# A change to a kernel

A Trainium2 kernel in raw Bass. Each change is traced through the code before it is run; then its result is given, and at the end why.

## The inputs

From the reference program:

~~~python
D_MODEL = 1024
BATCH = 1
SEQ = 1024
DEPTH = 1
CHUNK = 64
Q_BLOCK = 128
HEAD_DIM = 64
N_HEADS_A = 8
N_HEADS_B = 8
IDX_HEADS = 8
IDX_DIM = 64
TOPK_MAX = 256
ROPE_DIM = HEAD_DIM // 4
ROPE_THETA = 500000.0
N_GROUPS = 4
EXPERTS_PER_GROUP = 8
N_EXPERTS = N_GROUPS * EXPERTS_PER_GROUP
TOPK_IN_GROUP = 2
D_EXPERT = 512
EXPERT_BLOCK = 128
RMS_EPS = 1e-6
NEG_INF = -1e30
ATTN_SCALE = HEAD_DIM ** -0.5
IDX_SCALE = IDX_DIM ** -0.5
W_IN_SPLITS = (N_HEADS_A * HEAD_DIM, HEAD_DIM, HEAD_DIM, IDX_HEADS * IDX_DIM, IDX_DIM, IDX_HEADS,
               N_HEADS_B * HEAD_DIM, N_HEADS_B * HEAD_DIM, N_HEADS_B * HEAD_DIM, N_HEADS_B,
               D_MODEL, D_MODEL)
W_IN_COLS = sum(W_IN_SPLITS)
kernel_name = 'hybrid_dsa_fox_hiermoe_adaln_block'
_drawn_inputs = setup_inputs
def setup_inputs(seed: int = 0) -> dict:
    key = jax.random.key(seed)
    ks = jax.random.split(key, 24)
    L, D = DEPTH, D_MODEL
    def nrm(k, shape, scale):
        return jax.random.normal(k, shape, jnp.float32) * scale
    x = nrm(ks[0], (BATCH, SEQ, D), 1.0)
    c = nrm(ks[1], (BATCH, D), 1.0)
    start = jax.random.randint(ks[2], (BATCH, 1), 0, 64, dtype=jnp.int32) * CHUNK
    positions = (start + jnp.arange(SEQ, dtype=jnp.int32)[None, :]).astype(jnp.int32)
    return {
        'x': x,
        'c': c,
        'positions': positions,
        'w_mod': nrm(ks[3], (L, D, 6 * D), D ** -0.5),
        'b_mod': nrm(ks[4], (L, 6 * D), 0.02),
        'g_mix': 1.0 + nrm(ks[5], (L, D), 0.02),
        'w_in': nrm(ks[6], (L, D, W_IN_COLS), D ** -0.5),
        'b_forget': 2.0 + nrm(ks[7], (L, N_HEADS_B), 0.5),
        'w_out_a': nrm(ks[8], (L, N_HEADS_A * HEAD_DIM, D), (N_HEADS_A * HEAD_DIM) ** -0.5),
        'w_out_b': nrm(ks[9], (L, N_HEADS_B * HEAD_DIM, D), (N_HEADS_B * HEAD_DIM) ** -0.5),
        'w_out': nrm(ks[10], (L, D, D), D ** -0.5),
        'g_ffn': 1.0 + nrm(ks[11], (L, D), 0.02),
        'w_group': nrm(ks[12], (L, D, N_GROUPS), D ** -0.5),
        'b_group': nrm(ks[13], (L, N_GROUPS), 0.01),
        'w_router': nrm(ks[14], (L, D, N_EXPERTS), D ** -0.5),
        'b_router': nrm(ks[15], (L, N_EXPERTS), 0.01),
        'w_e_gate': nrm(ks[16], (L, N_EXPERTS, D, D_EXPERT), D ** -0.5),
        'w_e_up': nrm(ks[17], (L, N_EXPERTS, D, D_EXPERT), D ** -0.5),
        'w_e_down': nrm(ks[18], (L, N_EXPERTS, D_EXPERT, D), D_EXPERT ** -0.5),
        'g_final': 1.0 + nrm(ks[19], (D,), 0.02),
    }
def setup_inputs(seed=0):
    import zlib
    import numpy as np
    out = dict(_drawn_inputs(seed))
    spreads = {}
    factors = {'b_group': 6.754, 'b_router': 4.293, 'g_final': 2.839}
    for name, (base, spread) in spreads.items():
        noise = np.random.default_rng([zlib.crc32(name.encode()), seed]).standard_normal(out[name].shape)
        drawn = base * np.exp(spread * noise) if base else spread * noise
        out[name] = __import__('jax').numpy.asarray(drawn.astype(out[name].dtype))
    for name, factor in factors.items():
        out[name] = (out[name] * factor).astype(out[name].dtype)
    return out
~~~

## The kernel

This version passes the check below. Parts that the changes do not touch are left out, as marked.

~~~python
from contextlib import ExitStack
import numpy as np
import concourse.bass as bass
from concourse import mybir
F32 = mybir.dt.float32
F32R = mybir.dt.float32r
BF16 = mybir.dt.bfloat16
F16 = mybir.dt.float16
I32 = mybir.dt.int32
ALU = mybir.AluOpType
ACT = mybir.ActivationFunctionType
AX = mybir.AxisListType
ds = bass.ds
P = 128
D = 1024
S = 1024
KT = D // P
TT = S // P
HD = 64
NH = 8
# ... lines 21 to 38 left out
BLOCKS = (S * NSEL // TB + NE + AHEAD - 1) // AHEAD * AHEAD
RUN = S // TB
MORE = 5
ROWS = BLOCKS + AHEAD
# ... lines 43 to 45 left out
U = 1024
C_QA, C_KA, C_VA, C_QI, C_KI, C_WI = 0, 512, 576, 640, 1152, 1216
C_QB, C_KB, C_VB, C_F, C_GA, C_GB = 1224, 1736, 2248, 2760, 2768, 3792
P_KI, P_WI, P_F, P_KA, P_VA, P_N = 0, 64, 72, 80, 144, 208
W_KA, W_QI, W_KI, W_F, W_N = 0, 128, 640, 712, 720
# ... lines 51 to 58 left out
LEAD = 3
# ... lines 60 to 66 stand in the diff
O_ORDER = [(1, 0), (1, 1), (1, 2), (1, 3), (0, 0), (0, 1), (0, 2), (0, 3)]
# ... lines 68 to 77 left out
SLOTS = KT + 8
SLOT_COLS = [(C_GA + m * P, C_GB + m * P) for m in range(KT)]
SLOT_COLS += [(C_QA + 2 * k * P, C_QA + (2 * k + 1) * P) for k in range(2)]
SLOT_COLS += [(C_QB + p * P, C_KB + p * P) for p in range(PAIRS)]
# ... lines 82 to 90 stand in the diff
GROUP_AT = [0]
# ... lines 92 to 95 left out
class Tally:
    def __init__(self, sem):
        self.sem, self.n, self.i, self.per, self.n0 = sem, 0, None, 0, 0
    def up(self, ins, by=1):
# ... lines 100 to 102 left out
    def now(self):
        return self.n if self.i is None else self.i * self.per + self.n
# ... lines 105 to 110 left out
def build(nc, x, c, positions, w_mod, b_mod, g_mix, w_in, b_forget, w_out_a, w_out_b, w_out, g_ffn,
          w_group, b_group, w_router, b_router, w_e_gate, w_e_up, w_e_down, g_final, out):
    w_in_v = w_in[0].rearrange("(t p) n -> p t n", p=P)
    w_mod_v = w_mod[0].rearrange("(t p) n -> p t n", p=P)
    x_v = x[0].rearrange("(t p) d -> t p d", p=P)
# ... lines 116 to 122 left out
    with ExitStack() as ctx:
        def sb(name, shape, dt=F32):
            return ctx.enter_context(nc.sbuf_tensor(name, shape, dt))
        def sem(name):
            return ctx.enter_context(nc.semaphore(name))
        ident = sb("ident", [P, P])
        upper = sb("upper", [P, P])
        ones = sb("ones", [P, P])
# ... lines 131 to 144 left out
        def at(u, n, shape=None):
            a = arena[:, int(u * U):int(u * U) + n]
            if shape is not None:
                names = " ".join(f"a{k}" for k in range(len(shape)))
                a = a.rearrange(f"p ({names}) -> p {names}", **{f"a{k}": s for k, s in enumerate(shape)})
            return a
# ... lines 151 to 159 left out
        ps = ctx.enter_context(nc.psum_tensor("ps", [P, 8, 512], F32))
# ... lines 161 to 168 left out
        sil = sm(KT)
        bg = sm(24)
        bmod, gmix = bg[:, 0:16], bg[:, 16:24]
        a1 = sm(KT)
        sh1 = sm(KT)
        ssq = sm(TT)
        rstd = sm(TT)
        wi = sm(TT * NH, [TT, NH])
# ... lines 177 to 180 left out
        h_lo4, h_hi4 = ([fr(u + 4 * half, 4 * U, [4, KT, P]) for half in range(2)] for u in (0, 16))
        h_lo, h_hi = ([h4[t // 4][:, t % 4] for t in range(TT)] for h4 in (h_lo4, h_hi4))
# ... lines 183 to 194 stand in the diff
        qiT = at(24, 4 * U, [4, S])
        kT = at(28, 2 * U, [2, S])
        va = at(50.5, 512, [TT, HD])
        relu = [at(30, U), at(31, U), at(35, U)]
        qtm = [at(32, 512, [NH, HD]), at(32.5, 512, [NH, HD])]
        ktm = [at(33, 256, [2, P]), at(33.5, 256, [2, P])]
# ... lines 201 to 210 left out
        pos = sm(TT)
# ... lines 212 to 234 left out
        bias = [[at(u, U) for u in s] for s in ((34, 35), (0, 1))]
# ... lines 236 to 286 left out
        ib, iq, part, trash = dsp(ROWS), dsp(P), dsp(1), dsp(1)
# ... lines 288 to 395 left out
        qa_rope = sem("qa_rope")
# ... lines 397 to 403 stand in the diff
        pool_chain = sem("pool_chain")
        dve_chain = sem("dve_chain")
        silu_e = sem("silu_e")
        sil_ok = sem("sil_ok")
        p_in = sem("p_in")
        mrow_ps = sem("mrow_ps")
        mrow_ok = sem("mrow_ok")
# ... lines 411 to 414 left out
        acc_ok = sem("acc_ok")
        modp_ok = sem("modp_ok")
        mod1_ok = sem("mod1_ok")
        xt_ps = sem("xt_ps")
        xt_act = sem("xt_act")
        xt_dve = sem("xt_dve")
        ang_ok = sem("ang_ok")
        sin_ok = sem("sin_ok")
        ip_ps = sem("ip_ps")
        q_copied = sem("q_copied")
# ... lines 425 to 427 left out
        it_copied = sem("it_copied")
# ... lines 429 to 432 left out
        cum_sb = sem("cum_sb")
# ... lines 434 to 437 left out
        N_IU = NSB * NH
        block = ctx.enter_context(nc.Block())
# ... lines 440 to 473 stand in the diff
            def bias_rows(p):
                for z in range(2):
                    sp.dma_start(bias[p % 2][z], cum_d[2 * p + z:2 * p + z + 1, :].to_broadcast([P, S])).then_inc(row_in[p % 2], 16)
            def gate_store(m, j):
                sp.dma_start(gate_d[j * KT + m], stage[j]).then_inc(gate_out[j], 16)
            for j in range(2):
# ... lines 480 to 486 stand in the diff
                sp.wait_ge(gate_ps, 4 + 2 * s)
# ... lines 488 to 504 stand in the diff
                slot_load(s + 2)
            for p, s in enumerate(QK_SLOTS):
                sp.wait_ge(raw_ps, 2 * p + 2)
                if s + 2 < SLOTS:
# ... lines 509 to 515 left out
            for j in range(4):
                sp.dma_start(acc[2 + j], mod_d[j:j + 1, :].to_broadcast([P, D])).then_inc(mod_out, 16)
            sp.dma_start(gffn, g_ffn[0:1, :].to_broadcast([P, D])).then_inc(mod_out, 16)
# ... lines 519 to 523 left out
            def gates_back(u):
                m, half = u % KT, u // KT
                for g in range(2):
                    sp.dma_start(gates[u % 4][:, g, :], gate_d[g * KT + m][:, half * 512:half * 512 + 512]).then_inc(gate_in[u % 4], 16)
            def weights_out(n):
                for k in range(2):
                    kts = slice(4 * k, 4 * k + 4)
# ... lines 531 to 604 left out
            def link(ins):
                pool.wait_ge(pool_chain, chain.up(ins))
# ... lines 607 to 704 left out
        def _(act):
            act.wait_ge(mrow_ps, 1)
            act.activation(sil, ps[:, 7, 16:16 + KT], ACT.Exp, scale=-1.0).then_inc(silu_e, 1)
            def square(t):
                act.wait_ge(x_in[t], 16)
# ... lines 710 to 735 stand in the diff
            act.wait_ge(consts, 3)
            def project_out(t):
                act.wait_ge(ip_ps, t + 1)
                if t >= 2:
# ... lines 740 to 746 stand in the diff
                act.activation(q_rows[:, 0:512 - W_QI], first[:, W_QI:512], ACT.Copy).then_inc(q_copied, 1)
# ... lines 748 to 756 stand in the diff
            def high_slot(s, j):
# ... lines 758 to 765 stand in the diff
                    n = 2 * k + z
                    e = min(a + 512, WB[B0 + n // NH])
                    act.wait_ge(rel_ps, 2 * c + z + 1)
                    if n == 2:
                        act.wait_ge(k_spread, TT)
                        act.wait_ge(rope_ok, TT)
# ... lines 772 to 785 stand in the diff
            def gate(m, j):
                k = 2 * (m - 1) + j
                act.wait_ge(gate_ps, 4 + k + 1)
# ... lines 789 to 795 stand in the diff
                if q == 0:
                    act.wait_ge(mod_out, 16)
                act.activation(atm[q].rearrange("p h d -> p (h d)"), ps[:, QA_BANKS[q % 8], 0:256], ACT.Copy).then_inc(qa_tm, 1)
            def qa_turned(r):
                act.wait_ge(qat_ps, r + 1)
                t = 2 * r % TT
                act.activation(qaT[r // 4][:, :, t * P:(t + 2) * P], ps[:, 4 + r % 2, :].rearrange("p (j m) -> p j m", j=2), ACT.Copy).then_inc(qat_ok, 1)
            def raw_out(p, j):
                k = 2 * p + j
                act.wait_ge(raw_ps, k + 1)
                act.activation(raw[p][j], ps[:, 2 * (k % 2):2 * (k % 2) + 2, :].rearrange("p a n -> p (a n)"), ACT.Copy,
                               scale=float(HD ** -0.5) if j == 1 else 1.0).then_inc(raw_ok, 1)
            def v_out(v):
                act.wait_ge(v_ps, v + 1)
                k, a = v // 4, v % 4
                act.activation(vall[:, 2 * k:2 * k + 2, 2 * a:2 * a + 2, :].rearrange("q p t n -> q t p n"),
                               ps[:, 4 + a, :].rearrange("q (t p n) -> q t p n", t=2, p=2), ACT.Copy).then_inc(v_ok, 1)
            def exps(n):
                b = UNITS[n][2]
                for z in range(2):
                    buf, u = lg[n % 4][z][:, 0:WB[b]], 2 * (n % TT) + z
                    act.wait_ge(lg_done, 2 * n + z + 1)
                    act.activation(buf, buf, ACT.Exp, bias=nmax[:, u:u + 1], scale=-1.0, accum_out=rs[:, u:u + 1]).then_inc(p_done, 1)
# ... lines 819 to 963 left out
            for t in range(TT):
                act.wait_ge(x_in[t], 48)
# ... lines 966 to 971 left out
        def _(pe):
# ... lines 973 to 1033 stand in the diff
                blk, pair = B0 + 2 * k // NH, k % PAIRS
# ... lines 1035 to 1057 stand in the diff
                return pe.matmul(out, w_l, a_h, start=False, stop=last)
            def by_tokens(s, j, kt, bank, half):
                cols = slice(kt * P, (kt + 1) * P)
                return three_products(ps[:, bank, :].rearrange("p (t n) -> p t n", t=4), slot_hi(s, j)[:, cols], slot_lo(s, j)[:, cols],
                                      h_hi4[half][:, :, kt, :], h_lo4[half][:, :, kt, :], kt == 0, kt == KT - 1)
# ... lines 1063 to 1068 left out
            def piece(g, kt):
                j, half = g // 2, g % 2
                if kt == 0:
                    pe.wait_ge(slot_rest, j + 1)
                    pe.wait_ge(h_rest, 4 * half + 4)
                    if g == 0:
                        pe.wait_ge(it_copied, 2 * TT)
# ... lines 1076 to 1080 left out
            for c in range(2, len(CHUNKS)):
                index_scores(c)
                if c in PIECE_AFTER:
                    r = PIECE_AFTER.index(c)
                    for kt in range(r % 2 * 4, r % 2 * 4 + 4):
# ... lines 1086 to 1096 stand in the diff
            def gate(m, j):
# ... lines 1098 to 1101 left out
                for kt in range(KT):
                    for half in range(2):
                        x = by_tokens(m, j, kt, 2 * (k % 3) + half, half)
                x.then_inc(gate_ps, 1)
# ... lines 1106 to 1123 stand in the diff
                    pe.wait_ge(qa_tm, q - 7)
# ... lines 1125 to 1340 left out
            def expert(e, c, i, before):
                first = 0 if before is None else pe.value_load(run_at[0:1, ds(e, 1)], min_val=1, max_val=BLOCKS)
# ... lines 1343 to 1368 left out
        def _(dve):
            chain = Tally(dve_chain)
# ... lines 1371 to 1378 stand in the diff
                for t in range(KT):
                    m = dve.scalar_tensor_tensor(a, w[:, t, :], sil[:, t:t + 1], a, ALU.mult, ALU.add)
# ... lines 1381 to 1399 stand in the diff
            def mean(t):
                dve.wait_ge(ssq_ok, t + 1)
                dve.tensor_scalar(ssq[:, t:t + 1], ssq[:, t:t + 1], 1.0 / D, EPS, ALU.mult, ALU.add).then_inc(ms_ok, 1)
            dve.wait_ge(mrow_ps, 1)
            dve.wait_ge(silu_e, 1)
# ... lines 1405 to 1439 stand in the diff
            magic = float(1.5 * 2 ** 23)
# ... lines 1441 to 1446 left out
            link(dve.scalar_tensor_tensor(angr, angk, -p2, angr, ALU.mult, ALU.add))
# ... lines 1448 to 1453 stand in the diff
                dve.tensor_tensor(h_lo[t], hT[t], h_hi[t].bitcast(F32), ALU.subtract).then_inc(h_rest, 1)
# ... lines 1455 to 1458 left out
            link(dve.tensor_tensor(cos2[:, :, 1, :], cos2[:, :, 0, :], cos2[:, :, 0, :], ALU.mult))
# ... lines 1460 to 1466 stand in the diff
                tq, tk = rt[t % 2], rk[t % 2]
# ... lines 1468 to 1471 left out
                chain.up(dve.tensor_tensor(tq[:, 0], q, cs.to_broadcast([P, NH, ROPE]), ALU.mult))
# ... lines 1473 to 1484 left out
                m.then_inc(rope_ok, 1)
# ... lines 1486 to 1495 stand in the diff
                chain.up(dve.memset(fx[:, 0, :], 0.0))
# ... lines 1497 to 1502 left out
            def running_out():
                dve.wait_ge(cum_ps, 1)
                dve.tensor_copy(cum.rearrange("p a b -> p (a b)"), ps[:, 6, 0:TT * NH]).then_inc(cum_sb, 1)
            def running_turned_out():
                dve.wait_ge(cum_ps, 2)
                cps = ps[0:NH, 6:8, :].rearrange("p a b -> p (a b)")
                dve.tensor_scalar(cumT[0:NH, :], cps, -1.0, None, ALU.mult).then_inc(cum_sb, 1)
            for n in range(N_IU):
# ... lines 1511 to 1516 left out
                else:
                    dve.wait_ge(score_ok, n)
# ... lines 1519 to 1524 stand in the diff
# ... lines 1525 to 1528 left out
            dve.wait_ge(dve_chain, chain.now())
            scb = [sc[:, MOFF[b]:MOFF[b] + WB[b]] for b in range(B0, TT)]
            def count_block(op, thr, b):
                if b >= 2:
                    dve.wait_ge(dve_chain, chain.now() - 1)
                chain.up(dve.tensor_scalar(junk[b % 2][:, 0:WB[B0 + b]], scb[b], thr(b), None, op, ALU.add,
                                           accum_out=cnt[:, b:b + 1]))
            def count(op, thr):
                for b in range(NSB):
                    count_block(op, thr, b)
                dve.wait_ge(dve_chain, chain.now())
# ... lines 1540 to 1562 left out
            root = float(HD ** -0.5)
# ... lines 1564 to 1596 left out
            def signs_back():
# ... lines 1598 to 1600 left out
                dve.wait_ge(dve_chain, chain.now())
# ... lines 1602 to 1622 left out
# ... lines 1623 to 1629 stand in the diff
                while k < len(steps) and (at_cost + steps[k][0] / 2) * sum(room.values()) <= at_room * sum(c for c, _ in steps):
# ... lines 1631 to 1634 left out
# ... lines 1635 to 1646 stand in the diff
                for step in parts[s][:early]:
                    step()
# ... lines 1649 to 1654 stand in the diff
# ... lines 1655 to 1903 left out
~~~

## The check

Each version is built for the chip and then run in the instruction-level simulator with its race detector on. The run must end, and the outputs must be finite and agree with the reference within bounds. A version can fail by a data race, a semaphore race, a deadlock, NaN or inf, wrong values, a read of memory that it has not written, or a refusal by the build. The simulator fills memory that was never written with NaN and refuses most reads of bytes that still belong to an earlier tile.

## Change 1, to the kernel above

~~~diff
--- before.py
+++ after.py
@@ -60,7 +60,9 @@
 SCORE_PAIRS = (TT - TOPK // P) * NH // 2
 CHUNKS = [(k, a) for k in range(SCORE_PAIRS) for a in range(0, (TOPK // P + 2 * k // NH + 1) * P, 512)]
 LAST_CHUNK = {k: c for c, (k, a) in enumerate(CHUNKS)}
-CHUNK_BANKS = ((0, 2), (1, 3), (4, 5))
+CHUNK_BANKS = ((4, 5), (0, 1), (2, 3))
+PARTS = 4
+EARLY_TILES = 3
 PIECE_AFTER = (4, 8, 14, 20, 25, 30, 34, 37)
 BITS = 31
 N_G = NT * KT
@@ -82,9 +84,12 @@
 SLOT_COLS += [(C_VB + 2 * k * P, C_VB + (2 * k + 1) * P) for k in range(2)]
 N_GATES = 4 + 2 * (KT - 1)
 QA_BANKS = (6, 7, 4, 5, 0, 1, 2, 3)
-MOD_ROWS = {(1, 0): (0, 1), (1, 1): (2, 3), (2, 0): (4, 5), (6, 0): (6, 7)}
-CUM_AT, CUM_TURNED_AT = 2, 4
+MOD_ROWS = {(1, 0): (0, 1), (1, 1): (2, 3), (3, 0): (4,), (4, 0): (5,), (6, 0): (6,), (6, 1): (7,)}
+MOD_AT = {2: 8, 3: 9, 4: 10, 5: 11}
+CUM_AT, CUM_TURNED_AT = 1, 4
 PT = 8
+XT_TURNED = TT // 2 + 1 + TT
+XT_DONE = XT_TURNED + 2 + 3 * (PARTS - 1)
 def key_groups(n):
     b = UNITS[n][2]
     return [range(k, min(k + 2, b + 1)) for k in range(0, b + 1, 2)]
@@ -183,12 +188,13 @@
         hT4 = [q[:].rearrange("p (t k n) -> p t k n", t=4, k=KT) for q in plain_quads]
         hT = [hT4[t // 4][:, t % 4] for t in range(TT)]
         xs = at(37, 8 * U, [TT, D])
-        mod1 = [at(u, 4 * U, [KT // 2, 1024]) for u in (16, 21, 25, 30)]
+        mod1 = [at(u, 4 * U, [KT, 512]) for u in (16, 21, 25, 30)]
         wcat = at(8, KT * W_N, [KT, W_N])
         rows_c, rows_bg, rows_f = at(14, P), at(14.125, P), at(14.375, P)
         rows_p = at(14.25, P).bitcast(I32)
         sq_out = [at(45 + z, U) for z in range(2)]
-        mrow = [at(47 + z / 2, 512) for z in range(2)]
+        mrow = at(47, 512)
+        part_sums = [at(49 + i / 2, 512) for i in range(PARTS)]
         acc = [at(49, U), at(50, U)] + [at(45 + j, U) for j in range(4)]
         mod2 = [at(37, 4 * U, [KT, 512]), at(41, 4 * U, [KT, 512])]
         mod2_last = at(24, 4 * U, [KT, 512])
@@ -397,7 +403,7 @@
         c_in = sem("c_in")
         x_in = [sem(f"x_in{t}") for t in range(TT)]
         mod_in = [sem(f"mod_in{k}") for k in range(4)]
-        wi_in = [sem(f"wi_in{k}") for k in range(2)]
+        wf_in = sem("wf_in")
         stand = sem("stand")
         consts = sem("consts")
         freq_ok = sem("freq_ok")
@@ -440,34 +446,43 @@
         @block.sync
         def _(sp):
             sp.dma_start(rows_c[0:KT, :], c.rearrange("o (t p) -> (o t) p", p=P)).then_inc(c_in, 16)
-            for t in range(TT):
+            for t in range(TT // 2):
                 sp.dma_start(xs[:, t, :], x_v[t]).then_inc(x_in[t], 16)
             sp.dma_start(rows_bg[0:16, :], b_mod[0, 0:2 * D].rearrange("(t p) -> t p", p=P)).then_inc(p_in, 16)
             sp.dma_start(rows_bg[16:24, :], g_mix[0].rearrange("(t p) -> t p", p=P)).then_inc(p_in, 16)
             sp.dma_start(rows_p[0:TT, :], positions[0].rearrange("(t p) -> t p", p=P)).then_inc(p_in, 16)
             sp.dma_start(bfb, b_forget[0:1, :].to_broadcast([P, NH])).then_inc(p_in, 16)
-            for k in range(4):
-                sp.dma_start(mod1[k], w_mod_v[:, k % 2 * 4:k % 2 * 4 + 4, k // 2 * D:(k // 2 + 1) * D]).then_inc(mod_in[k], 16)
-            for k in range(2):
-                kts = slice(4 * k, 4 * k + 4)
-                sp.dma_start(wcat[:, kts, 0:W_F], w_in_v[:, kts, C_KA:C_KA + W_F]).then_inc(wi_in[k], 16)
-            sp.dma_start(wcat[:, :, W_F:W_N], w_in_v[:, :, C_F:C_F + NH], allow_slow_non_contiguous=True).then_inc(wi_in[1], 16)
+            def mod_part(i):
+                for j in range(2):
+                    sp.dma_start(mod1[i][:, :, j * 256:(j + 1) * 256], w_mod_v[:, :, j * D + i * 256:j * D + (i + 1) * 256]).then_inc(mod_in[i], 16)
+            def wcat_part(i):
+                kts = slice(2 * i, 2 * i + 2)
+                sp.dma_start(wcat[:, kts, 0:W_F], w_in_v[:, kts, C_KA:C_KA + W_F]).then_inc(mod_in[i], 16)
+            wcat_part(0)
+            mod_part(0)
+            for t in range(TT // 2, TT):
+                sp.dma_start(xs[:, t, :], x_v[t]).then_inc(x_in[t], 16)
+            sp.dma_start(wcat[:, :, W_F:W_N], w_in_v[:, :, C_F:C_F + NH], allow_slow_non_contiguous=True).then_inc(wf_in, 16)
+            for i in range(1, PARTS):
+                wcat_part(i)
+                mod_part(i)
             def slot_load(s):
                 for j, col in enumerate(SLOT_COLS[s]):
                     sp.dma_start(slot_raw(s, j).rearrange("p (t n) -> p t n", t=KT), w_in_v[:, :, col:col + P]).then_inc(slot_in[(s - 1) % 2 if s else 2], 16)
             sp.wait_ge(xt_ps, 16)
-            sp.wait_ge(modp_ok, 1)
-            for n in range(4, 10):
+            for n in range(4, 8):
                 if n == 6:
                     slot_load(0)
-                if n == 6:
+                if n == 5:
+                    sp.wait_ge(modp_ok, 2)
+                if n == 4:
                     sp.wait_ge(consts, 4)
                     sp.dma_start(at(45, 4 * U)[0:1, :], b_mod[0:1, 2 * D:6 * D]).then_inc(c_in, 16)
                 if n >= 6:
-                    sp.wait_ge(acc_ok, n - 3)
+                    sp.wait_ge(acc_ok, n - 2)
                 sp.dma_start(mod2[n % 2], w_mod_v[:, :, n * 512:(n + 1) * 512]).then_inc(mod_in[n % 2], 16)
             for s in range(1, 3):
-                sp.wait_ge(acc_ok, 6 + s)
+                sp.wait_ge(acc_ok, 5 + s)
                 slot_load(s)
             def last_mod(n):
                 sp.dma_start(mod2_last, w_mod_v[:, :, n * 512:(n + 1) * 512]).then_inc(mod_in[n % 2], 16)
@@ -480,7 +495,7 @@
                 sp.wait_ge(gate_ok, 2 * j + 2)
                 gate_store(0, j)
             sp.wait_ge(score_ok, N_IU)
-            last_mod(10)
+            last_mod(8)
             for s in GATE_SLOTS:
                 sp.wait_ge(gate_ok, 4 + 2 * s - 1)
                 gate_store(s, 0)
@@ -488,17 +503,17 @@
                 slot_load(s + 2)
                 sp.wait_ge(gate_ok, 4 + 2 * s)
                 gate_store(s, 1)
-                if s == 3:
-                    sp.wait_ge(acc_ok, 9)
-                    last_mod(11)
-                if s == 5:
+                if s + 1 in MOD_AT and s >= 2:
+                    sp.wait_ge(acc_ok, MOD_AT[s])
+                    last_mod(MOD_AT[s + 1])
+                if s == 6:
                     sp.wait_ge(cum_sb, 2)
                     sp.dma_start(cum_d, cumT[0:NH, :]).then_inc(cum_out, 16)
-                if s == 6:
+                if s == 7:
                     sp.wait_ge(cum_out, 16)
                     bias_rows(0)
                 if s == 7:
-                    sp.wait_ge(mrow_ok, 10)
+                    sp.wait_ge(mrow_ok, 9)
                     sp.dma_start(mod_d.rearrange("(o j) d -> o (j d)", o=1), at(45, 4 * U)[0:1, :]).then_inc(mod_out, 16)
             for k, s in enumerate(QA_SLOTS):
                 sp.wait_ge(qa_ps, TT * k + TT)
@@ -710,26 +725,43 @@
                 if t >= 2:
                     act.wait_ge(ssq_ok, t - 1)
                 act.activation(sq_out[t % 2], xs[:, t, :], ACT.Square, accum_out=ssq[:, t:t + 1]).then_inc(ssq_ok, 1)
-            def turned_x(t):
-                act.wait_ge(xt_ps, 2 * t + 1)
-                act.activation(hT[t][:, 0:4, :], ps[:, 2 * t % 6, :].rearrange("p (j m) -> p j m", j=4), ACT.Copy).then_inc(xt_act, 1)
-            square(0)
-            for t in range(TT):
-                if t + 1 < TT:
-                    square(t + 1)
+            def turned_x(t, h):
+                act.wait_ge(xt_ps, 2 * t + h + 1)
+                bank = (2 * t + h) % 6 if t < TT // 2 else 6 + h
+                act.activation(hT[t][:, 4 * h:4 * h + 4, :], ps[:, bank, :].rearrange("p (j m) -> p j m", j=4), ACT.Copy).then_inc(xt_act, 1)
+            def root(t):
                 act.wait_ge(ms_ok, t + 1)
                 act.activation(rstd[:, t:t + 1], ssq[:, t:t + 1], ACT.Sqrt).then_inc(sqrt_ok, 1)
+            def modulated(kt, half):
+                act.wait_ge(mod1_ok, 2 * (kt // 2) + 2)
+                act.activation(hT4[half][:, :, kt, :], hT4[half][:, :, kt, :], ACT.Identity, bias=sh1[:, kt:kt + 1], scale=a1[:, kt:kt + 1]).then_inc(xt_act, 1)
+            square(0)
+            for t in range(TT // 2):
+                if t + 1 < TT // 2:
+                    square(t + 1)
+                root(t)
                 if t >= 1:
-                    turned_x(t - 1)
-            turned_x(TT - 1)
-            for i, bank in enumerate((6, 4)):
-                act.wait_ge(mrow_ps, i + 3)
-                act.activation(mrow[i][0:1, :], ps[0:1, bank, :], ACT.Copy).then_inc(mrow_ok, 1)
-            act.wait_ge(mod1_ok, 2)
-            act.wait_ge(xt_dve, TT)
-            for kt in (0, 3, 6):
-                for half in range(2):
-                    act.activation(hT4[half][:, :, kt, :], hT4[half][:, :, kt, :], ACT.Identity, bias=sh1[:, kt:kt + 1], scale=a1[:, kt:kt + 1]).then_inc(xt_act, 1)
+                    turned_x(t - 1, 0)
+            turned_x(TT // 2 - 1, 0)
+            for t in range(TT // 2, TT):
+                square(t)
+                root(t)
+                if t == TT - 2:
+                    act.wait_ge(mrow_ps, 3)
+                    act.activation(mrow[0:1, :], ps[0:1, 6, :], ACT.Copy).then_inc(mrow_ok, 1)
+            act.wait_ge(xt_act, TT // 2)
+            act.wait_ge(xt_dve, TT // 2)
+            modulated(0, 0)
+            for t in range(TT // 2, TT):
+                for h in range(2):
+                    turned_x(t, h)
+            act.wait_ge(xt_act, XT_TURNED)
+            modulated(0, 1)
+            modulated(1, 1)
+            for i in range(1, PARTS):
+                modulated(2 * i, 0)
+                modulated(2 * i, 1)
+                modulated(2 * i + 1, 1)
             act.wait_ge(ang_ok, 1)
             act.activation(sin2[:, :, 0, :], angr, ACT.Sin).then_inc(sin_ok, 1)
             act.activation(cos2[:, :, 0, :], angr, ACT.Sin, scale=0.5).then_inc(sin_ok, 1)
@@ -740,7 +772,7 @@
                     act.wait_ge(it_ps, t - 1)
                     act.wait_ge(rope_ok, t - 1)
                     act.wait_ge(k_spread, t - 1)
-                first, second = ps[:, 2 + t % 2, :], ps[:, t % 2, 0:W_N - 512]
+                first, second = ps[:, 2 * (t % 3), :], ps[:, 2 * (t % 3) + 1, 0:W_N - 512]
                 q_rows = qtm[t % 2].rearrange("p h d -> p (h d)")
                 act.activation(kraw[t % 2][:, P_KI:P_KA], second[:, W_KI - 512:W_N - 512], ACT.Copy).then_inc(q_copied, 1)
                 act.activation(kraw[t % 2][:, P_KA:P_N], first[:, W_KA:W_QI], ACT.Copy).then_inc(q_copied, 1)
@@ -748,9 +780,9 @@
                 act.activation(q_rows[:, 512 - W_QI:512], second[:, 0:W_KI - 512], ACT.Copy).then_inc(q_copied, 1)
             def turned_out(t):
                 act.wait_ge(it_ps, t + 1)
-                act.activation(qiT[:, :, t * P:(t + 1) * P], ps[:, 4 + t % 2, :].rearrange("p (j m) -> p j m", j=4),
+                act.activation(qiT[:, :, t * P:(t + 1) * P], ps[:, 6, :].rearrange("p (j m) -> p j m", j=4),
                                ACT.Copy).then_inc(it_copied, 1)
-                act.activation(kT[:, :, t * P:(t + 1) * P], ps[:, 6 + t % 2, 0:2 * P].rearrange("p (j m) -> p j m", j=2),
+                act.activation(kT[:, :, t * P:(t + 1) * P], ps[:, 7, 0:2 * P].rearrange("p (j m) -> p j m", j=2),
                                ACT.Copy).then_inc(it_copied, 1)
             def high_h(t):
                 act.activation(h_hi[t], hT[t], ACT.Copy).then_inc(h_rounded, 1)
@@ -758,8 +790,8 @@
                 if j == 0:
                     act.wait_ge(slot_in[(s - 1) % 2 if s else 2], 32 * ((s - 1) // 2 + 1) if s else 32)
                 act.activation(slot_hi(s, j), slot_raw(s, j), ACT.Copy).then_inc(slot_rounded, 1)
-            act.wait_ge(xt_act, TT + 6)
-            act.wait_ge(xt_dve, TT + 10)
+            act.wait_ge(xt_act, XT_DONE)
+            act.wait_ge(xt_dve, TT // 2 + PARTS)
             def positive(c):
                 k, a = CHUNKS[c]
                 for z in range(2):
@@ -772,14 +804,26 @@
                     if n >= 3:
                         act.wait_ge(score_ok, n - 2)
                     act.activation(relu[n % 3][:, a:e], ps[:, CHUNK_BANKS[c % 3][z], 0:e - a], ACT.Relu, scale=float(HD ** -0.5)).then_inc(relu_ok, 1)
-            for t in range(TT + 1):
-                if t < TT:
-                    high_h(t)
-                    project_out(t)
-                if t == TT:
-                    positive(0)
-                if t >= 1:
-                    turned_out(t - 1)
+            def tile_out(t):
+                high_h(t)
+                project_out(t)
+            tile_out(0)
+            tile_out(1)
+            turned_out(0)
+            tile_out(2)
+            turned_out(1)
+            tile_out(3)
+            turned_out(2)
+            tile_out(4)
+            turned_out(3)
+            turned_out(4)
+            tile_out(5)
+            tile_out(6)
+            turned_out(5)
+            tile_out(7)
+            turned_out(6)
+            positive(0)
+            turned_out(7)
             def gate_half(g):
                 act.wait_ge(gate_ps, g + 1)
                 act.activation(stage[g // 2][:, g % 2 * 512:g % 2 * 512 + 512], ps[:, 6 + g % 2, :], ACT.Sigmoid).then_inc(gate_ok, 1)
@@ -789,7 +833,7 @@
                 act.wait_ge(gate_out[j], 16 * m)
                 act.activation(stage[j], ps[:, 2 * (k % 3):2 * (k % 3) + 2, :].rearrange("p a n -> p (a n)"), ACT.Sigmoid).then_inc(gate_ok, 1)
             def mod_row(n):
-                act.wait_ge(mrow_ps, n + 5)
+                act.wait_ge(mrow_ps, n + 4)
                 act.activation(acc[2 + n // 2][0:1, n % 2 * 512:n % 2 * 512 + 512], ps[0:1, 6 + n % 2, :], ACT.Copy).then_inc(mrow_ok, 1)
             def qa_copy(q):
                 act.wait_ge(qa_ps, q + 1)
@@ -973,61 +1017,95 @@
             pe.wait_ge(consts, 3)
             pe.wait_ge(c_in, 16)
             pe.transpose(ps[:, 7, 16:16 + KT], rows_c[0:KT, :], ident[0:KT, 0:KT]).then_inc(mrow_ps, 1)
-            for t in range(TT):
+            def turn_x(t):
                 pe.wait_ge(xn_ok, t + 1)
                 for h in range(2):
-                    if t >= 3:
-                        pe.wait_ge((xt_act, xt_dve)[h], t - 2)
+                    if t == 3:
+                        pe.wait_ge((xt_act, xt_dve)[h], 1)
+                    if t == 4:
+                        pe.wait_ge((mrow_ok, mod1_ok)[h], 1 + h)
+                    if t > 4:
+                        pe.wait_ge(xt_act, 2 * t - 4 + h)
                     for j in range(4):
                         kt = 4 * h + j
-                        m = pe.transpose(ps[:, (2 * t + h) % 6, j * P:(j + 1) * P], xs[:, t, kt * P:(kt + 1) * P], ident[:])
+                        m = pe.transpose(ps[:, (2 * t + h) % 6 if t < TT // 2 else 6 + h, j * P:(j + 1) * P], xs[:, t, kt * P:(kt + 1) * P], ident[:])
                     m.then_inc(xt_ps, 1)
+            for t in range(TT // 2):
+                turn_x(t)
             pe.wait_ge(sil_ok, 2)
             pe.transpose(ps[:, 7, 32:56], rows_bg[0:24, :], ident[0:24, 0:24])
             pe.transpose(ps[:, 7, 56:56 + TT], rows_f[0:TT, :], ident[0:TT, 0:TT]).then_inc(mrow_ps, 1)
-            for i, bank in enumerate((6, 4)):
-                if i == 1:
-                    pe.wait_ge(xt_act, TT)
+            pe.wait_ge(mod_in[0], 48)
+            for kt in range(KT):
+                m = pe.matmul(ps[0:1, 6, :], sil[:, kt:kt + 1], mod1[0][:, kt, :], start=kt == 0, stop=kt == KT - 1)
+            m.then_inc(mrow_ps, 1)
+            def column_sums(i):
+                if i == 0:
+                    pe.wait_ge(mrow_ok, 1)
+                    pe.wait_ge(sil_ok, 3)
+                else:
+                    pe.wait_ge(acc_ok, i)
+                    pe.wait_ge(mod_in[i], 48)
+                if i == 1 or i == 2:
+                    pe.wait_ge(xt_act, XT_TURNED)
+                if i == 3:
+                    pe.wait_ge(mod1_ok, 4)
+                for k in range(4):
+                    cols = slice(k * P, (k + 1) * P)
+                    if i == 0:
+                        m = pe.matmul(ps[:, 7, k:k + 1], mrow[0:1, cols], ones[0:1, 0:1], start=True, stop=True)
+                    else:
+                        m = pe.matmul(ps[:, 7 - i % 2, k:k + 1], part_sums[i][:, cols], ones[:, 0:1], start=True, stop=True)
+                m.then_inc(modp_ok, 1)
+            def first_columns(t, kt):
+                return pe.matmul(ps[:, 2 * (t % 3), :], hT[t][:, kt, :], wcat[:, kt, 0:512], start=kt == 0, stop=kt == KT - 1)
+            def second_columns(t, kt):
+                return pe.matmul(ps[:, 2 * (t % 3) + 1, 0:W_N - 512], hT[t][:, kt, :], wcat[:, kt, 512:W_N], start=kt == 0, stop=kt == KT - 1)
+            column_sums(0)
+            for kt in range(KT):
+                i = kt // 2
+                if kt % 2 == 0:
+                    if i == 0:
+                        pe.wait_ge(wf_in, 16)
+                    pe.wait_ge(xt_act, TT // 2 + 1 if i == 0 else XT_TURNED + 3 * i)
+                else:
+                    pe.wait_ge(xt_dve, TT // 2 + 1 + i)
+                for t in range(EARLY_TILES):
+                    first_columns(t, kt)
+                    m = second_columns(t, kt)
+                    if kt == KT - 1:
+                        m.then_inc(ip_ps, 1)
+                if kt < 2:
+                    turn_x(4 + 2 * kt)
+                    turn_x(5 + 2 * kt)
+                if kt == 1:
+                    column_sums(1)
+                if kt in (2, 4):
+                    column_sums(kt // 2 + 1)
+            def project_first(t):
+                if t == EARLY_TILES:
+                    pe.wait_ge(xt_act, XT_DONE)
+                pe.wait_ge(q_copied, 4 * (t - 2))
                 for kt in range(KT):
-                    if kt % 4 == 0:
-                        pe.wait_ge(mod_in[2 * i + kt // 4], 16)
-                    m = pe.matmul(ps[0:1, bank, :], sil[:, kt:kt + 1], mod1[2 * i + kt // 4][:, kt % 4, 0:512], start=kt == 0, stop=kt == KT - 1)
-                m.then_inc(mrow_ps, 1)
-                for h in range(2):
-                    pe.wait_ge((acc_ok, mrow_ok)[h], i + 1)
-                    for k in range(8 * i + 4 * (1 - h), 8 * i + 4 * (1 - h) + 4):
-                        if h == 0:
-                            m = pe.matmul(ps[:, 7, k:k + 1], acc[i][:, (k % KT) * P:(k % KT + 1) * P], ones[:, 0:1], start=True, stop=True)
-                        else:
-                            m = pe.matmul(ps[:, 7, k:k + 1], mrow[i][0:1, k % 4 * P:(k % 4 + 1) * P], ones[0:1, 0:1], start=True, stop=True)
-            m.then_inc(modp_ok, 1)
+                    first_columns(t, kt)
+            def project_second(t):
+                for kt in range(KT):
+                    m = second_columns(t, kt)
+                m.then_inc(ip_ps, 1)
             def project(t):
-                if t >= 2:
-                    pe.wait_ge(q_copied, 4 * (t - 1))
-                for kt in range(KT):
-                    if t == 0 and kt % 3 == 0:
-                        pe.wait_ge(xt_act, TT + 2 * (kt // 3) + 2)
-                    elif t == 0:
-                        pe.wait_ge(xt_dve, TT + 2 * (kt - kt // 3))
-                    if t == 0 and kt % 4 == 0:
-                        pe.wait_ge(wi_in[kt // 4], 16 + 16 * (kt // 4))
-                    pe.matmul(ps[:, 2 + t % 2, :], hT[t][:, kt, :], wcat[:, kt, 0:512],
-                              start=kt == 0, stop=kt == KT - 1)
-                for kt in range(KT):
-                    m = pe.matmul(ps[:, t % 2, 0:W_N - 512], hT[t][:, kt, :], wcat[:, kt, 512:W_N],
-                                  start=kt == 0, stop=kt == KT - 1)
-                m.then_inc(ip_ps, 1)
+                project_first(t)
+                project_second(t)
             def turn(t):
                 pe.wait_ge(rope_ok, t + 1)
                 pe.wait_ge(q_copied, 4 * (t + 1))
                 pe.wait_ge(k_spread, t + 1)
-                if t >= 2:
-                    pe.wait_ge(it_copied, 2 * (t - 1))
+                if t >= 1:
+                    pe.wait_ge(it_copied, 2 * t)
                 q = qtm[t % 2].rearrange("p h d -> p (h d)")
                 for j in range(4):
-                    pe.transpose(ps[:, 4 + t % 2, j * P:(j + 1) * P], q[:, j * P:(j + 1) * P], ident[:])
+                    pe.transpose(ps[:, 6, j * P:(j + 1) * P], q[:, j * P:(j + 1) * P], ident[:])
                 for j in range(2):
-                    m = pe.transpose(ps[:, 6 + t % 2, j * P:(j + 1) * P], ktm[t % 2][:, j, :], ident[:])
+                    m = pe.transpose(ps[:, 7, j * P:(j + 1) * P], ktm[t % 2][:, j, :], ident[:])
                 m.then_inc(it_ps, 1)
             def index_scores(c):
                 k, a = CHUNKS[c]
@@ -1035,23 +1113,33 @@
                 e = min(a + 512, WB[blk])
                 if c < 2:
                     pe.wait_ge(it_copied, 2 * (blk + 1))
-                    pe.wait_ge(q_copied, 4 * (TT - 1 + c))
+                    pe.wait_ge(q_copied, 4 * (TT - 2 + c))
                 elif c == 2:
                     pe.wait_ge(it_copied, 2 * TT)
+                    pe.wait_ge(q_copied, 4 * TT)
                 else:
                     pe.wait_ge(relu_ok, 2 * (c - 2))
                 for z in range(2):
                     half = slice(z * HD, (z + 1) * HD)
                     pe.matmul(ps[:, CHUNK_BANKS[c % 3][z], 0:e - a], qiT[half, pair, blk * P:(blk + 1) * P],
                               kT[half, 0, a:e], start=True, stop=True).then_inc(rel_ps, 1)
-            for t in range(TT + 1):
-                if t < TT:
-                    project(t)
-                if t == TT:
-                    index_scores(0)
-                    index_scores(1)
-                if t >= 1:
-                    turn(t - 1)
+            project(3)
+            turn(0)
+            project_first(4)
+            turn(1)
+            project_second(4)
+            turn(2)
+            project_first(5)
+            turn(3)
+            project_second(5)
+            turn(4)
+            project(6)
+            turn(5)
+            project(7)
+            turn(6)
+            index_scores(0)
+            index_scores(1)
+            turn(7)
             def three_products(out, w_h, w_l, a_h, a_l, first, last):
                 pe.matmul(out, w_h, a_h, start=first, stop=False)
                 pe.matmul(out, w_h, a_l, start=False, stop=False)
@@ -1086,11 +1174,12 @@
                         piece(r // 2, kt)
             def running_gates():
                 pe.wait_ge(f_pre, 1)
-                pe.wait_ge(mrow_ok, 8)
+                pe.wait_ge(mrow_ok, 5)
                 pe.matmul(ps[:, 6, 0:TT * NH], upper[:], fl.rearrange("p a b -> p (a b)"), start=True, stop=False)
                 pe.matmul(ps[:, 6, 0:TT * NH], ones[:], fx.rearrange("p a b -> p (a b)"), start=False, stop=True).then_inc(cum_ps, 1)
             def running_gates_turned():
                 pe.wait_ge(cum_sb, 1)
+                pe.wait_ge(mrow_ok, 7)
                 for t in range(TT):
                     m = pe.transpose(ps[0:NH, 6 + t // 4, (t % 4) * P:(t % 4 + 1) * P], cum[:, t, :], ident[:])
                 m.then_inc(cum_ps, 1)
@@ -1106,18 +1195,18 @@
             def mod_row(n):
                 if n == 0:
                     pe.wait_ge(gate_ok, 4)
-                if n == 6:
-                    pe.wait_ge(cum_sb, 2)
-                pe.wait_ge(acc_ok, n + 3)
+                if n in (4, 6):
+                    pe.wait_ge(cum_sb, n // 2 - 1)
+                pe.wait_ge(acc_ok, n + 4)
                 if n >= 2:
-                    pe.wait_ge(mrow_ok, n + 1)
+                    pe.wait_ge(mrow_ok, n)
                 pe.matmul(ps[0:1, 6 + n % 2, :], ones[:, 0:1], acc[2 + n // 2][:, n % 2 * 512:n % 2 * 512 + 512], start=True, stop=True).then_inc(mrow_ps, 1)
             def qa_tile(q):
                 s, t = KT + q // TT, q % TT
                 if t == 0:
                     pe.wait_ge(slot_rest, 2 * s + 2)
                 if q == 0:
-                    pe.wait_ge(mrow_ok, 10)
+                    pe.wait_ge(mrow_ok, 9)
                 if q in (2, 4, 6):
                     pe.wait_ge(gate_ok, N_GATES - 3 + q // 2)
                 if q >= 8:
@@ -1371,8 +1460,8 @@
             def link(ins):
                 dve.wait_ge(dve_chain, chain.up(ins))
             def mod_sums(n):
-                w = mod2[n % 2] if n < 10 else mod2_last
-                dve.wait_ge(mod_in[n % 2], 16 * ((n - 4) // 2 + 2))
+                w = mod2[n % 2] if n < 8 else mod2_last
+                dve.wait_ge(mod_in[n % 2], 16 * ((n - 4) // 2 + 4))
                 a = acc[n // 2][:, (n % 2) * 512:(n % 2 + 1) * 512]
                 if n == 4:
                     dve.wait_ge(c_in, 32)
@@ -1381,19 +1470,30 @@
                     if t < KT - 1:
                         link(m)
                 m.then_inc(acc_ok, 1)
-            def first_sums(h):
-                a = acc[h][:, 512:1024]
-                for t in range(KT):
-                    w = mod1[2 * h + t // 4][:, t % 4, 512:1024]
-                    if t % 4 == 0:
-                        dve.wait_ge(mod_in[2 * h + t // 4], 16)
+            def first_sums(i, part):
+                a = part_sums[i]
+                for t in part:
+                    w = mod1[i][:, t, :]
                     if t == 0:
+                        dve.wait_ge(mod_in[i], 48)
                         link(dve.tensor_scalar(a, w, sil[:, 0:1], None, ALU.mult))
                         continue
                     m = dve.scalar_tensor_tensor(a, w, sil[:, t:t + 1], a, ALU.mult, ALU.add)
                     if t < KT - 1:
                         link(m)
-                m.then_inc(acc_ok, 1)
+                    else:
+                        m.then_inc(acc_ok, 1)
+            def modulation(i):
+                sums, cols, more = ps[:, 7 - i % 2, 0:4], slice(2 * i, 2 * i + 2), slice(KT + 2 * i, KT + 2 * i + 2)
+                dve.wait_ge(modp_ok, i + 1)
+                dve.tensor_tensor(sh1[:, cols], sums[:, 0:2], bmod[:, cols], ALU.add).then_inc(mod1_ok, 1)
+                link(dve.tensor_tensor(a1[:, cols], sums[:, 2:4], bmod[:, more], ALU.add))
+                dve.scalar_tensor_tensor(a1[:, cols], a1[:, cols], 1.0, gmix[:, cols], ALU.add, ALU.mult).then_inc(mod1_ok, 1)
+                dve.wait_ge(mod1_ok, 2 * i + 2)
+                dve.wait_ge(xt_act, TT // 2)
+                dve.wait_ge(xt_dve, TT // 2)
+                kt = 2 * i + 1
+                dve.tensor_scalar(hT4[0][:, :, kt, :], hT4[0][:, :, kt, :], a1[:, kt:kt + 1], sh1[:, kt:kt + 1], ALU.mult, ALU.add).then_inc(xt_dve, 1)
             def turned_x(t):
                 dve.wait_ge(xt_ps, 2 * t + 2)
                 dve.tensor_copy(hT[t][:, 4:8, :], ps[:, (2 * t + 1) % 6, :].rearrange("p (j m) -> p j m", j=4)).then_inc(xt_dve, 1)
@@ -1405,35 +1505,38 @@
             link(dve.tensor_scalar(sil, sil, 1.0, None, ALU.add))
             link(dve.reciprocal(sil, sil))
             dve.tensor_tensor(sil, sil, ps[:, 7, 16:16 + KT], ALU.mult).then_inc(sil_ok, 1)
-            mean(0)
-            for t in range(TT):
-                if t + 1 < TT:
-                    mean(t + 1)
+            def normed(t):
                 dve.wait_ge(sqrt_ok, t + 1)
                 link(dve.reciprocal(rstd[:, t:t + 1], rstd[:, t:t + 1]))
                 dve.tensor_scalar(xs[:, t, :], xs[:, t, :], rstd[:, t:t + 1], None, ALU.mult).then_inc(xn_ok, 1)
+            mean(0)
+            for t in range(TT // 2):
+                if t + 1 < TT // 2:
+                    mean(t + 1)
+                normed(t)
                 if t >= 1:
                     turned_x(t - 1)
             dve.wait_ge(p_in, 64)
             dve.tensor_copy(rows_f[0:TT, :], rows_p[0:TT, :]).then_inc(sil_ok, 1)
-            turned_x(TT - 1)
-            dve.wait_ge(sil_ok, 1)
+            turned_x(TT // 2 - 1)
             dve.wait_ge(mrow_ps, 2)
             chain.up(dve.tensor_copy(bg, ps[:, 7, 32:56]))
-            link(dve.tensor_copy(pos, ps[:, 7, 56:56 + TT]))
-            first_sums(0)
-            first_sums(1)
-            dve.wait_ge(modp_ok, 1)
-            dve.tensor_tensor(sh1, ps[:, 7, 0:KT], bmod[:, 0:KT], ALU.add).then_inc(mod1_ok, 1)
-            link(dve.tensor_tensor(a1, ps[:, 7, KT:2 * KT], bmod[:, KT:2 * KT], ALU.add))
-            dve.scalar_tensor_tensor(a1, a1, 1.0, gmix, ALU.add, ALU.mult).then_inc(mod1_ok, 1)
-            dve.wait_ge(mod1_ok, 2)
-            dve.wait_ge(xt_act, TT)
-            for kt in range(KT):
-                if kt % 3:
-                    for half in range(2):
-                        dve.tensor_scalar(hT4[half][:, :, kt, :], hT4[half][:, :, kt, :], a1[:, kt:kt + 1], sh1[:, kt:kt + 1], ALU.mult, ALU.add).then_inc(xt_dve, 1)
+            dve.wait_ge(dve_chain, chain.now())
+            dve.tensor_copy(pos, ps[:, 7, 56:56 + TT]).then_inc(sil_ok, 1)
+            dve.wait_ge(sil_ok, 3)
+            for t in range(TT // 2, TT):
+                mean(t)
+                normed(t)
+            modulation(0)
+            first_sums(1, range(KT))
+            first_sums(2, range(2))
+            modulation(1)
+            first_sums(2, range(2, KT))
+            first_sums(3, range(2))
+            modulation(2)
+            first_sums(3, range(2, KT))
             dve.wait_ge(freq_ok, HALF)
+            dve.wait_ge(sil_ok, 3)
             for t in range(TT):
                 chain.up(dve.tensor_scalar(ang[:, t, :], invf, pos[:, t:t + 1], None, ALU.mult))
             dve.wait_ge(dve_chain, chain.now())
@@ -1448,6 +1551,7 @@
             link(dve.scalar_tensor_tensor(angr, angk, -p3, angr, ALU.mult, ALU.add))
             pi = float(np.nextafter(np.float32(np.pi), np.float32(0)))
             dve.tensor_scalar(angr, angr, pi, -pi, ALU.min, ALU.max).then_inc(ang_ok, 1)
+            modulation(3)
             def low_h(t):
                 dve.wait_ge(h_rounded, t + 1)
                 dve.wait_ge(ip_ps, t + 1)
@@ -1460,7 +1564,7 @@
             chain.up(dve.tensor_scalar(cos2[:, :, 0, :], cos2[:, :, 1, :], -2.0, 1.0, ALU.mult, ALU.add))
             link(dve.tensor_scalar(sin2[:, :, 1, :], sin2[:, :, 0, :], -1.0, None, ALU.mult))
             link(dve.tensor_copy(cos2[:, :, 1, :], cos2[:, :, 0, :]))
-            for t in range(TT):
+            def rope(t):
                 dve.wait_ge(q_copied, 4 * (t + 1))
                 if t >= 2:
                     dve.wait_ge(it_ps, t - 1)
@@ -1486,10 +1590,24 @@
                 if t == TT - 1:
                     dve.wait_ge(k_spread, TT)
                     dve.scalar_tensor_tensor(fe, fall, -1.0, fall, ALU.mult, ALU.max).then_inc(f_ready, 1)
-                if t < TT - 1:
-                    low_h(t)
-                if t < TT - 2:
-                    mod_sums(4 + t)
+            mod_sums(4)
+            rope(0)
+            rope(1)
+            low_h(0)
+            low_h(1)
+            rope(2)
+            low_h(2)
+            mod_sums(5)
+            rope(3)
+            rope(4)
+            low_h(3)
+            low_h(4)
+            mod_sums(6)
+            rope(5)
+            low_h(5)
+            rope(6)
+            low_h(6)
+            rope(7)
             def log_gates():
                 dve.wait_ge(f_exp, 2)
                 link(dve.scalar_tensor_tensor(fl, fall, 0.0, fe, ALU.min, ALU.subtract))
@@ -1519,6 +1637,8 @@
                     dve.scalar_tensor_tensor(s_blk, relu[n % 3][:, 0:w], wi[:, blk, h:h + 1], s_blk, ALU.mult, ALU.add).then_inc(score_ok, 1)
                 if n == 1:
                     low_h(TT - 1)
+                if n == 9:
+                    mod_sums(7)
                 if n in (3, 5):
                     low_slot(0, (n - 3) // 2)
                 if n in (36, 38):
@@ -1623,7 +1743,7 @@
             steps = [(6.0, count_first), (8.0, signs_out)]
             steps += [(c, f) for _ in range(BITS) for c, f in zip([0.35] + [0.3 + (B0 + b) / 7 for b in range(NSB)] + [0.4], search)]
             steps += [(5.0, signs_back), (6.0, count_above)] + [(1.0 + (B0 + b) * 0.8, lambda b=b: choose(b)) for b in range(NSB)]
-            room = {s: 19.0 - {2: 6, 4: 1, 5: 7, KT: 0, KT + 1: 8, KT + 2: 4, KT + 3: 4, SLOTS - 2: 5, SLOTS - 1: 9}.get(s, 0) for s in range(1, SLOTS)}
+            room = {s: 19.0 - {2: 7, 3: 6, 4: 6, 5: 7, KT: 0, KT + 1: 8, KT + 2: 4, KT + 3: 4, SLOTS - 2: 5, SLOTS - 1: 9}.get(s, 0) for s in range(1, SLOTS)}
             parts, k, at_cost, at_room = {s: [] for s in room}, 0, 0, 0
             for s in range(1, SLOTS):
                 at_room += room[s]
@@ -1635,12 +1755,8 @@
             for s in range(1, SLOTS):
                 if s == 1:
                     log_gates()
-                if s == 4:
-                    running_out()
-                if s == 5:
-                    running_turned_out()
-                if s in (2, 5):
-                    mod_sums(10 + s // 5)
+                if s in MOD_AT:
+                    mod_sums(MOD_AT[s])
                 if s == KT + 4:
                     dve.wait_ge(cum_out, 16)
                 early = len(parts[s]) // 2
@@ -1649,6 +1765,10 @@
                 if s + 1 < SLOTS:
                     for j in range(2):
                         low_slot(s + 1, j)
+                if s == 2:
+                    running_out()
+                if s == 5:
+                    running_turned_out()
                 if s == KT + 1:
                     for q in range(TT):
                         rope_a(q)
~~~

### Trace

1. Hunks in order.
- Constants: CHUNK_BANKS becomes ((4,5),(0,1),(2,3)); PARTS, EARLY_TILES, MOD_AT are new; MOD_ROWS and CUM_AT are altered. XT_TURNED = 4+1+8 = 13, XT_DONE = 13+2+9 = 24.
- Buffers: mod1 is four [KT,512] parts, mrow is one 512 row at 47, part_sums sit at 49, 49.5, 50, 50.5. wf_in replaces wi_in.
- sync: x, wcat and mod loads interleave; mod_in[i] gets three DMAs; the mod2 loop is n = 4..7; last_mod carries 8..11; cum_d and bias_rows move one slot later.
- act: turned_x covers both halves for t >= 4, plus modulated; project banks are 2*(t%3) and +1; turned_out uses banks 6 and 7.
- pe: turn_x is split, column_sums and early tiles are new, project and turn are reordered, waits renumbered.
- dve: first_sums per part, modulation(i), new rope/low_h/mod_sums order, running_out at s=2, room altered.

2. mod_in. Part i adds 16 (wcat) + 32 (mod) = 48, and the users wait for 48. Then mod_sums(4) waits 16*(0+4) = 64, n=6 waits 80, n=8 waits 96, n=10 waits 112; odd n match on mod_in[1]. Can DMA n=4 help meet the 48? SP issues it after `sp.wait_ge(xt_ps, 16)`, and PE reaches xt_ps 16 only past its own `pe.wait_ge(mod_in[0], 48)`. DMA n=5 waits modp_ok 2, which follows the PE and DVE waits on mod_in[1]. Neither can.

3. x transposes. t=0..3 use banks 0,1 / 2,3 / 4,5 / 0,1; t=3 waits xt_act 1 and xt_dve 1. t=4, h=0 takes bank 6 after mrow_ok 1; h=1 takes bank 7 after mod1_ok 2, so DVE has read the sums. xt_act is 4 after the first four tiles, 5 after modulated(0,0), then 6,7 for tile 4. t=5 waits 6 and 7, t=7 waits 10 and 11: exactly the previous tile's halves.

4. Bank 7 early. The bg and pos copies are read before `pe.wait_ge(sil_ok, 3)` lets column_sums(0) write. sil_ok is 1 (sil), 2 (rows_f), 3 (pos), all from DVE. Does the chain close on itself? column_sums(0) needs mrow_ok 1, ACT gives it at t=6 after ms_ok 7, and DVE reaches mean(6) without needing modp_ok. No cycle.

5. column_sums. i=1 (bank 6) and i=2 (bank 7) wait xt_act 13, so ACT is through with both banks. i=3 reuses bank 6 after mod1_ok 4, past modulation(1). modulation reads `ps[:, 7 - i % 2, 0:4]`, the same bank. Each part holds shift columns i*256.. and scale columns D+i*256.., so sums 0:2 are shift kt 2i, 2i+1 and sums 2:4 are scale; bmod and gmix slices agree. Each column is its own start/stop matmul, so cleared bits spoil nothing.

6. Early tiles. At kt=0 PE waits wf_in, xt_act 5. The ACT instruction behind 5 first waited xt_act 4 and xt_dve 4, so banks 0..5 are drained. kt=1 waits xt_dve 5. kt=2 waits 16: 14 and 15 are (0,1),(1,1), and 16 is modulated(2,0). kt=4 waits 19, kt=6 waits 22; odd kt wait xt_dve 6, 7, 8. wcat rows 2,3 come under mod_in[1], waited in column_sums(1) at kt=1; rows 4,5 at kt=2; rows 6,7 at kt=4. Six accumulation groups are open, one per bank, so start flags do not clear each other.

7. Cycle check there. modulation(1) needs modp_ok 2, PE gives it after kt=1 with acc_ok 1 and xt_act 13. modulation(2) needs column_sums(2), after kt=2, which needs only mod1_ok 4. column_sums(3), after kt=4, needs acc_ok 3, which precedes the angle work; PE kt=6 then needs modulation(3). It moves.

8. Main projections. Tile 3 waits q_copied 4 and XT_DONE; tile 7 (banks 2,3) waits 20, covering tile 4. turn(t) waits it_copied 2t for the single pair of banks 6,7; turn(0) follows rope(0), behind modulation(3). Walk: ACT tile_out(2) needs it_ps 1, from turn(0) after project(3), which needs q_copied 4. ACT tile_out(3) needs it_ps 2; PE gives turn(1) after project_first(4), needing 8. turned_out(4) precedes tile_out(5) and needs turn(4), rope(4), q_copied 20: done. turn(7) waits it_copied 14, turned_out(6), ahead of positive(0) on ACT. positive(0) needs index_scores(0), ahead of turn(7) on PE. No wait circle.

9. Score chunks. c=0 in banks 4,5 waits q_copied 24 (tile 5); c=1 in 0,1 waits 28 (tile 6); c=2 in 2,3 waits 32 (tile 7). c=3 waits relu_ok 2. Forty chunks end on banks 4,5; the gate(1) waits on relu_ok are left out.

10. acc_ok: 3 from first_sums, then 4 + (n-4) for mod_sums(n). mod2[0] is reloaded at 4, mod2[1] at 5, slot loads 1 and 2 at 6 and 7, last_mod(9), (10), (11) at 8, 9, 10. PE mod_row(n) waits n+4. mrow_ok is n+2 after mod_row(n); PE waits n for bank reuse, qa_tile waits 9, sync waits 9. mrow_ps is 3 before the rows, so ACT's n+4 fits.

11. Running sums. running_gates waits mrow_ok 5 (rows 0..3), mod_row(4) waits cum_sb 1, the turned form waits cum_sb 1 and mrow_ok 7 (row 5), mod_row(6) waits cum_sb 2. DVE gives cum_sb 1 after low_slot at s=2 and cum_sb 2 after low_slot at s=5; the turned product at 4 precedes it. SP waits for cum_sb 2 at s=6. last_mod(9) is issued at SP s=2 after gate_ok 8, whose gates need only DVE s=1 work. Consistent.

12. Overlays. part_sums[3] at 50.5 shares bytes with va. va's writer is unprinted, but its input can only come from q_copied, after ip_ps, which follows column_sums(3) on PE, where matmuls complete in order. h_hi at 16..24 overlies mod1[0] and mod1[1]; high_h follows `act.wait_ge(xt_dve, TT // 2 + PARTS)`. low_h still waits ip_ps t+1, raised only after both column groups.

13. The 45..49 strip. The b_mod load now waits only xt_ps 16 and consts 4. mrow's last reader, column_sums(0), is before turn_x(4) on PE; square(7) precedes xt_ps 16 through ssq_ok, ms_ok, sqrt_ok, xn_ok. The load is ordered. What Pool waits for before consts 4 is left out; if it were modp_ok 1 alone, square(7)'s write to sq_out[1] would be unordered with it. Likewise slot_raw(0) is not printed, and slot_load(0) now follows modp_ok 2 while mod1[3] may still be read. Neither can be settled.

14. Forecast: every printed count, bank handover and order closes. The riskiest new access is turn_x(4..7) sharing banks 6 and 7 with the modulation sums, closed by `pe.wait_ge((mrow_ok, mod1_ok)[h], 1 + h)` and `pe.wait_ge(xt_act, 2 * t - 4 + h)`. The remaining doubt is a race through the unprinted Pool wait or slot 0's place. A pass is expected.

Verdict before the run: it passes the check (chance of passing: 69 in 100).

### Result

The version passed the check. It also gave the right result on a Trainium2 chip.

## Why change 1 passed

A near version failed with a semaphore race:

~~~text
SemaphoreRace: SP (I-82) increments semaphore 214:mod_in1 from 48 to 64 and is not ordered after DVE (I-10011)'s wait for it >= 48, which can be met by SP (I-69) (incremented it to 16), SP (I-70) (incremented it to 32), SP (I-71) (incremented it to 48) and also by SP (I-70) (incremented it to 32), SP (I-71) (incremented it to 48) and this update: on hardware the wait may pass after either.
~~~

From that version to this one:

~~~diff
--- before.py
+++ after.py
@@ -474,4 +474,6 @@
                 if n == 6:
                     slot_load(0)
+                if n == 5:
+                    sp.wait_ge(modp_ok, 2)
                 if n == 4:
                     sp.wait_ge(consts, 4)
@@ -1044,4 +1046,5 @@
                 else:
                     pe.wait_ge(acc_ok, i)
+                    pe.wait_ge(mod_in[i], 48)
                 if i == 1 or i == 2:
                     pe.wait_ge(xt_act, XT_TURNED)
@@ -1063,5 +1066,4 @@
                 i = kt // 2
                 if kt % 2 == 0:
-                    pe.wait_ge(mod_in[i], 48)
                     if i == 0:
                         pe.wait_ge(wf_in, 16)
~~~

The easy break is the reuse of `mod_in[1]`. Part 1's three DMAs take it to 48, and DMA n = 5 raises the same semaphore to 64.

In the near version nothing ordered that DMA after the consumers' waits. Its message names SP (I-82) going from 48 to 64 against DVE (I-10011)'s wait for >= 48; the printed DVE line is likely `dve.wait_ge(mod_in[i], 48)` in `first_sums`. The message gives the rule: on hardware the wait may pass with some of the earlier increments and this one. The Trainium skill says the same of two DMAs in flight that share a semaphore.

Here n = 5 first runs `sp.wait_ge(modp_ok, 2)`. modp_ok reaches 2 in `column_sums(1)`, which waits `acc_ok` 1, raised by `first_sums(1, range(KT))` past DVE's wait.

PE's own wait moved too. At kt = 2 it came after `column_sums(1)`, but the new SP wait alone would already have made it safe (not run): DMA n = 5 would follow DVE's wait for 48, and so the three increments that PE's wait counts. `pe.wait_ge(mod_in[i], 48)` now stands inside `column_sums`, before the increment. DMA n = 4 on `mod_in[0]` is held by `xt_ps` 16, which PE reaches only past its wait for 48.

The trace in hindsight. Step 2 decided it: it asked which later DMA could help meet the 48 and closed both cases.

Step 7 is false if "which needs only mod1_ok 4" describes `column_sums(2)`: that waits acc_ok 2, mod_in[2] at 48 and xt_act 13. mod1_ok 4 enters through ACT's `modulated(2, 0)` before kt = 2. acc_ok 2 comes after `modulation(1)`, so no cycle arises.

Step 13's "would be unordered with it" can only concern Pool's unprinted work before consts 4. The b_mod load is ordered, as the step says: `sp.wait_ge(xt_ps, 16)` already follows square(7), whatever Pool waits for.

Steps 9, 12 and 13 touched left-out lines (gate waits, va's writer, Pool's wait, slot_raw(0)). The pass shows no race there in the simulator.

To carry over. When a change regroups DMAs onto a semaphore that a later DMA reuses, list every engine's wait for the old total and check for each that the later DMA's increment is ordered after the wait or after the increments that the wait counts, including a wait that stands after the signal the DMA relies on.
